# A change to a kernel

A Trainium2 kernel in raw Bass. Each change is traced through the code before it is run; then its result is given, and at the end why.

## The inputs

From the reference program:

~~~python
D_MODEL = 1024
BATCH = 1
SEQ = 512
DEPTH = 1
GRID_W = 64
CTX_LEN = 256
NA_HEADS = 8
NA_HEAD_DIM = 64
NA_WIDTH = NA_HEADS * NA_HEAD_DIM
NA_KH = 8
NA_KW = 16
NA_QB_W = 16
NA_KB_W = NA_QB_W + NA_KW
NA_NCB = GRID_W // NA_QB_W
HG_HEADS = 4
HG_DK = 128
HG_WIDTH = HG_HEADS * HG_DK
HG_CHUNK = 64
MIX_WIDTH = NA_WIDTH + HG_WIDTH
IN_COLS = 3 * NA_WIDTH + 5 * HG_WIDTH
PEER_HEADS = 8
PEER_NKEYS = 128
PEER_EXPERTS = PEER_NKEYS * PEER_NKEYS
PEER_TOPK = 16
PEER_DQ = 256
PEER_BLOCK = 128
N_MOD = 6
EPS = 1e-6
DEPTH_2 = 2
BLOCK = 128
RET_HEADS = 4
RET_DIM = 128
SB_HEADS = 8
SB_DIM = 64
DIFF_HEADS = 8
DIFF_DIM = 64
REL_BUCKETS = 32
REL_MAX_DIST = 128
D_FF = 2816
CONV_W = 3
ALPHA = (2 * DEPTH_2) ** 0.25
BETA = (8 * DEPTH_2) ** -0.25
LN_EPS = 1e-5
ROPE_BASE = 10000.0
RET_W = RET_HEADS * RET_DIM
SB_W = SB_HEADS * SB_DIM
EVEN_IN = 4 * RET_W + 3 * SB_W
EVEN_SPLITS = [RET_W, 2 * RET_W, 3 * RET_W, 4 * RET_W, 4 * RET_W + SB_W, 4 * RET_W + 2 * SB_W]
def setup_inputs(seed=0):
    out = dict(first_inputs(seed))
    for name, value in second_inputs(seed + 1).items():
        if name != "x":
            out[name + "_2"] = value
    return out
def setup_inputs(seed=0):
    import zlib
    import numpy as np
    out = dict(_drawn_inputs(seed))
    spreads = {}
    factors = {'b_mod': 4.555,
     'norm1': 4.495,
     'norm2': 13.128,
     'na_rpb': 8.0,
     'hg_lb': 4.556,
     'hg_norm': 5.717,
     'lam_q1_2': 8.0,
     'lam_k1_2': 8.0,
     'lam_q2_2': 42.44,
     'lam_k2_2': 33.528,
     'subln_g_2': 27.516,
     'conv_b_2': 6.339}
    for name, (base, spread) in spreads.items():
        noise = np.random.default_rng([zlib.crc32(name.encode()), seed]).standard_normal(out[name].shape)
        drawn = base * np.exp(spread * noise) if base else spread * noise
        out[name] = jnp.asarray(drawn.astype(out[name].dtype))
    for name, factor in factors.items():
        out[name] = (out[name] * factor).astype(out[name].dtype)
    return out
~~~

## The kernel

This version passes the check below. Parts that the changes do not touch are left out, as marked.

~~~python
from contextlib import ExitStack
import concourse.bass as bass
import numpy as np
from concourse import mybir
F32 = mybir.dt.float32
F32R = mybir.dt.float32r
U32 = mybir.dt.uint32
U8 = mybir.dt.uint8
ALU = mybir.AluOpType
ACT = mybir.ActivationFunctionType
AX = mybir.AxisListType
P = 128
D = 1024
KT = D // P
S = 512
C = 256
# ... lines 17 to 22 left out
HG_HEADS, HG_UNIT = 4, 128
# ... lines 24 to 28 left out
FT = D_FF // P
# ... lines 30 to 34 left out
LN_MIN = 2.0 ** -63
LN_EXP, SILU = "natural_log_exp_and_others", "silu_and_others"
# ... lines 37 to 66 left out
NORM_FROM = {name: KT * j for j, name in enumerate(("h1", "hc", "h2", "x2", "x3", "x4", "x5", "out"))}
PARAMS = [("norm1", KT), ("norm2", KT), ("norm_f", KT), ("b_mod", 48), ("hg_lb", 16), ("hg_norm", HG_HEADS),
# ... lines 69 to 75 left out
def build(nc, t):
    ctx = ExitStack()
    place = {}
    with ctx:
# ... lines 80 to 92 left out
        XL, XC = sb("XL", [P, KT, S]), sb("XC", [P, KT, C])
        HL, HC = sb("HL", [P, KT, S]), sb("HC", [P, KT, C])
# ... lines 95 to 105 left out
        PS = ctx.enter_context(nc.psum_tensor("PS", [P, 8 * 512], F32))
        PEER_UV = nc.dram_tensor("peer_uv", (NKEYS * NKEYS, 2 * D), F32, kind="Internal").ap()
        def bank(b, a=0, n=512):
            return PS[:, b * 512 + a:b * 512 + a + n]
        def ar(a, n):
            return AR[:, a:a + n]
        def par(name):
            a, n = PCOL[name]
            return PAR[:, a:a + n]
# ... lines 115 to 128 left out
        class Steps:
            def __init__(self, eng, s):
                self.eng, self.s, self.n = eng, s, 0
            def done(self, ins):
                ins.then_inc(self.s, 1)
                self.n += 1
            def wait(self):
                self.eng.wait_ge(self.s, self.n)
# ... lines 137 to 150 left out
        Z = [ar(12288, 3072), ar(15360, 3072)]
# ... lines 152 to 156 left out
        EW = ar(27648, 3072)
# ... lines 158 to 171 left out
        def rotary(eng, steps, src, dst, tmp):
            x1, x2 = (src.rearrange("p (n x) s -> p x n s", x=2)[:, x] for x in range(2))
            y1, y2 = (dst.rearrange("p (n x) s -> p x n s", x=2)[:, x] for x in range(2))
            cos, sin = (c.unsqueeze(1).to_broadcast([P, 2, S]) for c in (COS, SIN))
            ta, tb = (tmp[:, 1024 * j:1024 * j + 1024].rearrange("p (n s) -> p n s", n=2) for j in range(2))
            for y, c1, c2, op in ((y1, cos, sin, ALU.subtract), (y2, sin, cos, ALU.add)):
                eng.tensor_tensor(ta, x1, c1, ALU.mult)
                steps.done(eng.tensor_tensor(tb, x2, c2, ALU.mult))
                steps.wait()
                steps.done(eng.tensor_tensor(y, ta, tb, op))
                steps.wait()
# ... lines 183 to 188 left out
        BT = EW.rearrange("p (h k m) -> p h k m", h=NA_HEADS, k=NA_KH)
        HM = HLF[:, 3072:3584].bitcast(U8)
        MROWS = [ar(8192, 512), EW[:, 2048:2560], STAT[:]]
# ... lines 192 to 198 left out
        NA_STEPS = NA_HEADS // 2 * NCB
        HALVES = [slice(0, 64), slice(64, P)]
        NEGMAX, ROWSUM, ROWINV = (SMALL[:, 32 * j:32 * j + 32] for j in range(3))
        B = HLF[:, 0:3072]
# ... lines 203 to 208 stand in the diff
        Q2 = ar(6144, 2048).rearrange("p (a b) -> p a b", a=4)
        SCALL = ar(16384, 2048 * TT).rearrange("p (t a b) -> p t a b", t=TT, a=16)
        SC = [SCALL[:, j] for j in range(TT)]
        SC2 = ar(24576, 2048).rearrange("p (a b) -> p a b", a=16)
# ... lines 213 to 234 left out
        RO = EW[:, 0:2048].rearrange("p (a b) -> p a b", a=4)
        RSQ = HLF[:, 0:2048].rearrange("p (a b) -> p a b", a=4)
        RST = HLF[:, 2048:4096].rearrange("p (a b) -> p a b", a=4)
        SBL, SBP = [HLF[:, 0:SBW], EW[:, 0:SBW]], [HLF[:, SBW:2 * SBW], EW[:, SBW:2 * SBW]]
# ... lines 239 to 264 left out
        n1 = {"use": 0, **{k: sem(f"n1_{k}") for k in ("sq", "sum", "root", "scaled")}}
        rms_sems = {k: sem(f"rms_{k}") for k in ("res", "sq", "sum", "root", "scaled")}
        n2, nf = ({"use": j, **rms_sems} for j in range(2))
        ln_sems = {k: sem(f"ln_{k}") for k in ("res", "sq", "sum", "root", "scaled", "mean", "dev")}
        ln = [{"use": j, **ln_sems} for j in range(4)]
        def after(eng, s, key, n, per):
            eng.wait_ge(s[key], s["use"] * per + n)
        v_turned, eye_ready = sem("v_turned"), sem("eye_ready")
        proj = [sem(f"proj{j}_evacuated") for j in range(3)]
        na = {k: sem(f"na_{k}") for k in ("bias", "s", "max", "exp", "p", "t", "pt", "av", "o", "inv")}
        lb_ready = sem("lower_bound_ready")
        hg_sems = {k: sem(f"hg_{k}") for k in ("f", "lf", "ready", "qe", "at", "d", "e", "qk", "a", "p", "kd", "kt",
                                               "kz", "u")}
        hg = [{"use": d, **hg_sems} for d in range(2)]
# ... lines 279 to 292 left out
        up = [{"use": l, **up_sems} for l in range(2)]
# ... lines 294 to 296 left out
        def copy_rows(eng, i, done):
            rows, x = slice(COPY_ROWS * (i // 2), COPY_ROWS * (i // 2 + 1)), i % 2
# ... lines 299 to 301 left out
        def _(sp):
            sp.dma_start(XL[:], t["xl"]).then_inc(s_in, 16)
            sp.dma_start(PAR[:], t["par"]).then_inc(s_in, 16)
# ... lines 305 to 321 left out
        def _(pool):
# ... lines 323 to 329 left out
            for i in range(2 * NA_STEPS):
# ... lines 331 to 337 left out
                pool.tensor_tensor(NBM[i % 4].rearrange("p (k j) -> p k j", k=NA_KH), BT[:, h, :, QB - off:QB - off + KB],
                                   par("na_mask")[:, KB * b:KB * b + KB].unsqueeze(1).to_broadcast([P, NA_KH, KB]),
                                   ALU.add).then_inc(na["bias"], 1)
# ... lines 341 to 344 left out
            for d in range(2):
                s = hg[d]
                pool.memset(AT[d], 0.0).then_inc(s["at"], 1)
                after(pool, s, "ready", 1, 1)
                for y in range(14):
                    m, half = 1 << (y // 2), y % 2
                    if y >= 2:
                        after(pool, s, "qk", y - 1, 14)
                    bv = B[:, 1024 * half:1024 * half + 1024].rearrange("p (n m) -> p n m", m=2 * m)
                    ev = EW[:, 1024 * half:1024 * half + 1024].rearrange("p (n m) -> p n m", m=2 * m)
                    lo, hi = slice(0, m), slice(m, 2 * m)
                    n = 512 // m
                    qs, ks, ref = (hi, lo, bv[:, :, m - 1:m]) if d == 0 else (lo, hi, bv[:, :, m:m + 1])
# ... lines 358 to 368 stand in the diff
            pool.dma_start(KEYS, t["keys"]).then_inc(s_keys, 16)
            barrier(pool, 7)
            pool.wait_ge(uv_copied, 16 * (COPIES - NA_STEPS))
            pool.wait_ge(uv_copied_late, 16 * NA_STEPS)
            pool.wait_ge(chunk_used, FIRST["wq"] + 16)
            pool.wait_ge(pk_s, 16)
            for i, (tt, lo, hi) in enumerate(PARTS):
# ... lines 376 to 387 left out
            pool.wait_ge(proj[1], 8)
# ... lines 389 to 407 left out
        def _(pe):
# ... lines 409 to 412 left out
            def tile(xs, k, cols=slice(None)):
                return [x[:, k, cols] for x in xs]
            def tiles(c, n, xs, name, to, free, base=0, xs2=None, to2=None, follow=None, lead=None):
# ... lines 416 to 428 left out
                for i in range(together, n):
                    pe.wait_ge(w_split, nth_split(c + i) + 1)
                    b = base + i
                    if b >= 3:
                        if isinstance(free, dict):
                            after(pe, free, "res", b - 2, KT)
# ... lines 435 to 448 left out
            def token_tiles(c, stationary, first, free, base):
                if free is not None:
                    pe.wait_ge(free, base)
                for j in range(4):
                    pe.wait_ge(w_split, nth_split(c + j) + 1)
                    for i, (xs, cols) in enumerate(stationary):
# ... lines 455 to 460 left out
            def token_columns(n):
                return slice(P * n, P * n + P)
# ... lines 463 to 469 left out
            def add_up(b, x, k, s, ready, total):
                after(pe, s, ready, k + 1, KT)
# ... lines 472 to 492 left out
            main, side = (lambda i: bank(i % 3)), (lambda i: bank(3 + i % 3, 0, C))
            eyes = IDN_R[:].unsqueeze(1).to_broadcast([P, 4, P])
            def keep_clock(b, n):
                for _ in range(n):
                    pe.matmul(bank(b), IDN_R[:], eyes, start=True, stop=True)
# ... lines 498 to 501 left out
            total(1, SQ[:, 4096:6144].rearrange("p (k s) -> p k s", k=KT), None, C).then_inc(ctx_sum, 1)
# ... lines 503 to 508 left out
            keep_clock(5, 16)
            free = proj[0]
# ... lines 511 to 530 left out
            keep_clock(7, 8)
            barrier(pe, 2)
            def na_scores(t):
# ... lines 534 to 537 left out
                for x, r in enumerate(HALVES):
                    pe.matmul(bank(2 * (t % 2) + x, 256, 256), QT[r, pair, P * b:P * b + P], KC[r, pair, :],
                              start=True, stop=True)
                for x, r in enumerate(HALVES):
# ... lines 542 to 554 left out
            def na_values(t):
# ... lines 556 to 559 left out
                for j, w in enumerate((2 * b, 2 * b + 1, 8, 9)):
                    for x, r in enumerate(HALVES):
# ... lines 562 to 565 left out
            keep_clock(7, 6)
# ... lines 567 to 579 left out
            for d in range(2):
                s = hg[d]
                modulate(6)
                after(pe, s, "ready", 1, 1)
                for x in range(16):
                    half = x % 2
                    if x >= 2:
                        after(pe, s, "p", x - 1, 16)
                        after(pe, s, "qk", x - 1, 14)
                    for u in range(8):
                        a = (8 * half + u) * P
                        lhs, rhs = (Z[d], HQ) if x < 2 else (QK, QK)
                        mm = pe.matmul(PS[:, a:a + P], lhs[:, a:a + P], rhs[:, a:a + P], start=True, stop=True)
# ... lines 593 to 602 stand in the diff
                    mm.then_inc(s["kt"], 1)
                after(pe, s, "kz", 6, 6)
                for j in range(5):
                    for h in range(HG_HEADS):
                        u, n = unit(d, j, h)
                        mm = pe.matmul(bank(j, P * h, P), Z[d][:, u * P:u * P + P], IV[:, n, P * h:P * h + P],
# ... lines 609 to 611 left out
            for h in range(HG_HEADS):
# ... lines 613 to 621 left out
            for h in range(HG_HEADS):
# ... lines 623 to 628 left out
            keep_clock(1, 8)
            tiles(FIRST["out"], KT, MIXS, "mix1", main, n2, follow=rms(n2))
            passing(pe, 7)
            keep_clock(5, 22)
# ... lines 633 to 664 left out
            for k in range(KT):
                if k >= 3:
                    after(pe, nf, "res", k - 2, KT)
# ... lines 668 to 673 left out
            keep_clock(5, 13)
            free = proj[1]
# ... lines 676 to 680 left out
            keep_clock(7, 8)
            barrier(pe, 10)
            def rt_scores(t):
# ... lines 684 to 686 left out
                for x in range(2):
                    a = 2 * pair + x
                    for y, r in enumerate(HALVES):
# ... lines 690 to 715 left out
            keep_clock(0, 12)
            barrier(pe, 11)
            def sb_scores(h):
# ... lines 719 to 727 left out
                def diagonal(j):
                    score(j, SBK_TURNED, SBQ_TURNED, other, b, P * j, slice(P * j, P * j + P), j == 0)
                score(1, SBK, SBQ, own, b + 2, 0, slice(256, S), True)
                diagonal(0)
                score(0, SBK, SBQ, own, b + 1, 0, slice(128, S), True)
# ... lines 733 to 735 left out
                score(2, SBK, SBQ, own, b + 2, 256, slice(384, S), False).then_inc(st["z"], 1)
            def sb_weights(h):
# ... lines 738 to 741 left out
                def add(bb, at, n, lhs, a):
# ... lines 743 to 746 left out
                pe.matmul(bank(b, 0, 512), IDN_R[:], npast.unsqueeze(1).to_broadcast([P, 4, P]), start=False, stop=True,
                          skip_group_check=True)
                add(0, 0, 512, ntri, 0)
                add(1, 0, 384, ntri, 512)
                add(2, 0, 384, ntri, 896)
                add(1, 0, 384, none, 128)
                add(1, 128, 256, none, 896)
                add(1, 256, 128, none, 1152)
                add(2, 0, 256, none, 256)
                add(2, 128, 128, none, 1152)
                add(2, 256, 128, none, 384).then_inc(st["w"], 1)
# ... lines 758 to 836 left out
            keep_clock(4, 8)
# ... lines 838 to 842 left out
            def df_scores(i):
# ... lines 844 to 849 left out
                q, k = slice(P * ib, P * ib + P), slice(0, n)
                to = [bank(2 * (i % 2) + x, 0, n) for x in range(2)]
                for x in range(2):
                    for m, y in enumerate(STRIPS):
                        pe.matmul(to[x], IDN_R[:], y[h // 4][:, h % 4, S - n:S], start=(m == 0), stop=False)
                for a, b, last in ((DQH[:, h], DKH[h], False), (DQH[:, h], DKL[:, h], False), (DQL[:, h], DKH[h], True)):
                    for x in range(2):
                        r = slice(64 * x, 64 * x + 64)
                        mm = pe.matmul(to[x], a[r, q], b[r, k], start=False, stop=last)
# ... lines 859 to 877 left out
            for i in range(n_df + 3):
                if i < n_df:
                    df_scores(i)
                if i < 3:
                    keep_clock(6, 6)
# ... lines 883 to 898 left out
            keep_clock(0, 6)
            for h in range(2):
                turn_head(h)
            keep_clock(0, 8)
# ... lines 903 to 905 left out
            keep_clock(5, 15)
# ... lines 907 to 909 left out
        def _(act):
# ... lines 911 to 913 left out
            def root(out, src, scale, eps):
                steps.done(act.activation(out, src, ACT.Ln, scale=scale, bias=par(eps)))
                steps.wait()
                return act.activation(out, out, ACT.Exp, scale=-0.5)
            def rms(s, gain, shift, to):
                act.preload_act_table_set(LN_EXP)
                for k in range(KT):
                    after(act, s, "res", k + 1, KT)
                    act.activation(ar(S * k, S), XL[:, k, :], ACT.Square).then_inc(s["sq"], 1)
                after(act, s, "sum", 1, 1)
                root(STAT[:], bank(6), 1.0 / D, "eps").then_inc(s["root"], 1)
                scale(s, gain, shift, to)
            def scale(s, gain, shift, to):
                for k in range(KT):
                    after(act, s, "scaled", k + 1, KT)
                    act.activation(to[:, k, :], HL[:, k, :], ACT.Identity, scale=gain(k), bias=shift(k)).then_inc(norm_out, 1)
            def layer_norm(s, g, b):
                act.preload_act_table_set(LN_EXP)
                for k in range(KT):
                    after(act, s, "dev", k + 1, KT)
                    act.activation(ar(S * k, S), HL[:, k, :], ACT.Square).then_inc(s["sq"], 1)
                after(act, s, "sum", 1, 1)
                root(STAT[:], bank(7), 1.0 / D, "ln_eps").then_inc(s["root"], 1)
                scale(s, lambda k: g[:, k:k + 1], lambda k: b[:, k:k + 1], XL)
            def evacuate_rows(n, c, b):
                act.wait_ge(rows_clear, (1, 2, 2)[n])
                for q in range(4):
                    chunk(c + 4 * q + 3)
                    rows = slice(32 * q, 32 * q + 2)
                    act.activation(MROWS[n][rows, :], bank(b)[rows, :], ACT.Copy).then_inc(mod_rows, 1)
# ... lines 944 to 946 left out
            act.activation(CS[:], par("cc"), ACT.Silu).then_inc(cs_ready, 1)
            act.preload_act_table_set(LN_EXP)
# ... lines 949 to 951 left out
            root(SMALL[:], bank(1, 0, C), 1.0 / D, "eps").then_inc(ctx_root, 1)
# ... lines 953 to 960 left out
            free = proj[0]
            b = 0
            def done(ins):
                ins.then_inc(free, 1)
            for i in range(4):
                chunk(FIRST["q"] + i)
                done(act.activation(QT[:, i, :].rearrange("p (b r c) -> p r b c", b=NCB, r=ROWS),
                                    bank(b % 3).rearrange("p (r b c) -> p r b c", r=ROWS, b=NCB), ACT.Copy,
                                    scale=0.125))
                b += 1
            for i in range(4):
                chunk(FIRST["k"] + i)
                act.activation(KL[:, i, :], bank(b % 3), ACT.Copy)
                done(act.activation(KC[:, i, :], bank(3 + b % 3, 0, C), ACT.Copy))
                b += 1
            for i in range(4):
                chunk(FIRST["v"] + i)
                for w in range(NCB):
                    act.activation(VW[:, i, 2 * P * w:2 * P * w + 2 * P].rearrange("p (r j) -> p r j", r=ROWS),
                                   bank(b % 3).rearrange("p (r w) -> p r w", r=ROWS)[:, :, KC0[w]:KC0[w] + KB], ACT.Copy)
                done(act.activation(VC[:, i, :], bank(3 + b % 3, 0, C), ACT.Copy))
                b += 1
            for i in range(4):
                chunk(FIRST["hq"] + i)
                done(act.activation(HQ[:, 512 * i:512 * i + 512], bank(b % 3), ACT.Silu))
                b += 1
            for i in range(10):
# ... lines 988 to 993 stand in the diff
                    act.activation(Z[d][:, 512 * i:512 * i + 512], bank(b % 3), ACT.Sigmoid)
                    done(act.activation(Z[d][:, 2048 + C * i:2048 + C * i + C], bank(3 + b % 3, 0, C), ACT.Sigmoid))
                    b += 1
            chunk(FIRST["i"] + 3)
            for i in range(6):
                done(act.activation(IV[:, i, :], bank(i), ACT.Copy))
                b += 1
            for i in range(4):
# ... lines 1002 to 1007 stand in the diff
                    for x in range(2):
                        act.wait_ge(na["t"], 2 * t + x - 3)
                        if t >= 3:
                            act.wait_ge(na["av"], t - 2)
                        act.activation(NPT[x], bank(4 + x), ACT.Copy).then_inc(na["pt"], 1)
                if t < NA_STEPS:
                    for x in range(2):
# ... lines 1015 to 1017 left out
                            act.wait_ge(na["t"], i - 3)
                        act.activation(NP_[i % 4], bank(2 * (t % 2) + x), ACT.Exp, bias=NEGMAX[:, i:i + 1],
                                       accum_out=ROWSUM[:, i:i + 1]).then_inc(na["exp"], 1)
            barrier(act, 3)
# ... lines 1022 to 1047 stand in the diff
                act.activation(HLF[:, 2048 + 512 * h:2560 + 512 * h], bank(h), ACT.Square).then_inc(ho["sq"], 1)
            for h in range(HG_HEADS):
                act.wait_ge(ho["sum"], h + 1)
                root(EW[:, 512 * h:512 * h + 512], bank((4, 5, 1, 0)[h]), 1.0 / P, "eps").then_inc(ho["root"], 1)
            evacuate_rows(1, FIRST["mod2"], 6)
# ... lines 1053 to 1056 left out
            for i in range(16 + 2):
                if i < 16:
# ... lines 1059 to 1061 left out
                    act.activation(Q2[:, i % 4, :], bank(i % 3), ACT.Copy).then_inc(wq_evac, 1)
                if i >= 2:
                    q = i - 2
                    if q < 2 * TT:
                        tt, half = divmod(q, 2)
                        act.wait_ge(ht_full, q + 1)
                        act.activation(HT[:, tt, 512 * half:512 * half + 512], bank(3 + q % 3), ACT.Copy).then_inc(ht_evac, 1)
                    act.wait_ge(pk_s, q + 1)
                    act.activation(SCALL[:, :, q, :], bank(6 + q % 2).rearrange("p (t b) -> p t b", t=TT),
                                   ACT.Copy).then_inc(pk_sc, 1)
            def top_exp(i):
                lo, hi = PARTS[i][1:]
                act.wait_ge(pk_top, i + 1)
                act.activation(EXPV[:, lo:hi], EXPV[:, lo:hi], ACT.Exp).then_inc(pk_exp, 1)
            top_exp(0)
            for tt in range(TT):
                for j in range(0, SLOTS, 2):
# ... lines 1079 to 1081 left out
                    for i, (tile_of, lo, hi) in enumerate(PARTS):
# ... lines 1083 to 1087 left out
                    for x in range(2):
                        act.activation(WEIGHT[:, n + x:n + x + 1], GA[:, n + x:n + x + 1], ACT.Copy,
                                       scale=GATE[:, n + x:n + x + 1]).then_inc(weight_ready, 1)
                    for x in range(2):
# ... lines 1092 to 1094 left out
                        act.activation(DIAG[:, (n + x) % NDIAG, :], IDN[:], ACT.Copy,
                                       scale=WEIGHT[:, n + x:n + x + 1]).then_inc(diag_ready, 1)
                act.wait_ge(row_used, SLOTS * (tt + 1))
                for x in range(2):
                    act.activation(PO[:, tt, 512 * x:512 * x + 512], bank(2 * (tt % 2) + x), ACT.Copy).then_inc(po_evac, 1)
            barrier(act, 8)
            rms(nf, lambda k: par("norm_f")[:, k:k + 1], lambda k: 0.0, XL)
            barrier(act, 9)
            free = proj[1]
            b = 0
            for name, dst, func, by in (("rq", RQ, ACT.Copy, 1.0), ("rk", RK, ACT.Copy, 1.0), ("rg", RG, ACT.Silu, 1.0),
                                        ("sq", SBQ, ACT.Copy, 0.125), ("sk", SBK, ACT.Copy, 1.0)):
# ... lines 1107 to 1110 left out
            for name, dst, first in (("rv", RV, 4), ("sv", SV, 0)):
                chunk(FIRST[name] + 3)
                for i in range(TT):
                    act.activation(dst[:, i, :], bank(first + i), ACT.Copy).then_inc(free, 1)
            barrier(act, 10)
            act.preload_act_table_set(LN_EXP)
            for h in range(RET_HEADS):
                act.wait_ge(rt["av"], 2 * TT * (h // 2) + 2 * TT - 1 + h % 2)
                act.activation(RO[:, h, :], bank(3 + h % 2), ACT.Copy).then_inc(rt["o"], 1)
# ... lines 1120 to 1128 left out
            def sb_exp(h):
# ... lines 1130 to 1132 left out
                act.activation(SBA[h % 3][:, 0:512], bank(3 * (h % 2)), ACT.Exp)
                act.activation(tail(SBA[h % 3]), wide(3 * (h % 2) + 1), ACT.Exp).then_inc(st["a"], 1)
            for h in range(SB_HEADS):
# ... lines 1136 to 1141 left out
                steps.wait()
                steps.done(act.activation(x, x, ACT.Exp, scale=-1.0))
                steps.wait()
                act.activation(x, x, ACT.Ln, bias=par("one")).then_inc(st["l"], 1)
# ... lines 1146 to 1152 left out
            def ffn(l):
# ... lines 1154 to 1165 left out
                act.preload_act_table_set(SILU)
# ... lines 1167 to 1176 left out
            free = proj[2]
            b = 0
            for x in range(2):
                chunk(FIRST["dv"] + 4 * x + 3)
                for i in range(TT):
                    act.activation(DV[:, i, 512 * x:512 * x + 512], bank(4 - 4 * x + i), ACT.Copy).then_inc(dv_evac, 1)
            barrier(act, 15)
            act.wait_ge(df["lams"], 1)
            act.activation(LAMS[:, 2:4], bank(7, 0, 2), ACT.Exp).then_inc(df["lame"], 1)
# ... lines 1186 to 1189 left out
            for i in range(n_df + 4):
                if i < n_df:
# ... lines 1192 to 1195 left out
                    for x in range(2):
                        act.activation(DP[i % 3][x][:, 0:n], bank(2 * (i % 2) + x, 0, n), ACT.Exp,
                                       bias=DNM[:, 2 * i + x:2 * i + x + 1],
                                       accum_out=DRS[:, 2 * i + x:2 * i + x + 1]).then_inc(df["exp"], 1)
                if 2 <= i < n_df + 2:
# ... lines 1201 to 1205 left out
                    act.activation(DWT[k % 2][:, 0:n], bank(4 + k % 2, 0, n), ACT.Copy).then_inc(df["wt"], 1)
                if i >= 4:
                    k = i - 4
                    act.wait_ge(df["av"], k + 1)
                    act.activation(DO[:, k // TT, P * (k % TT):P * (k % TT) + P], bank(6 + k % 2, 0, P), ACT.Copy,
# ... lines 1211 to 1220 left out
        def _(dve):
            steps = Steps(dve, dve_step)
            def split_chunk(c, g=0, per=0):
# ... lines 1224 to 1228 left out
                dve.tensor_tensor(lo, x, hi.bitcast(F32), ALU.subtract).then_inc(w_split, 1)
            ahead = NSLOT - 1
            def first_chunks(name):
                for c in range(ahead):
                    split_chunk(FIRST[name] + c)
# ... lines 1234 to 1236 left out
            def split_tile(x, hi, lo, to, n=1):
                steps.done(dve.tensor_copy(hi, x))
                steps.wait()
                dve.tensor_tensor(lo, x, hi.bitcast(F32), ALU.subtract).then_inc(to, n)
# ... lines 1241 to 1246 left out
            def finish(s, src, name, x, parts):
                after(dve, s, "root", 1, 1)
# ... lines 1249 to 1255 left out
            def layer_norm(s, early, name, x, parts):
                after(dve, s, "mean", 1, 1)
                for k in range(KT):
                    dve.scalar_tensor_tensor(HL[:, k, :], bank(6), -1.0 / D, XL[:, k, :], ALU.mult,
                                             ALU.add).then_inc(s["dev"], 1)
# ... lines 1261 to 1270 left out
            def add_bias(n, b):
                a = 16 * n
                dve.wait_ge(mod_turned, n + 1)
                return dve.tensor_tensor(MOD[:, a:a + 16, :].rearrange("p (q j) x -> p q j x", q=4), turned_rows(b),
                                         par("b_mod")[:, a:a + 16].rearrange("p (q j) -> p q j", q=4).unsqueeze(3
                                         ).to_broadcast([P, 4, 4, 2]), ALU.add)
            first_chunks("q")
            add_bias(0, 6).then_inc(mod_ready, 1)
            dve.wait_ge(mod_ready, 1)
            dve.scalar_tensor_tensor(A1[:], MOD[:, 8:16, :], 1.0,
                                     par("norm1").unsqueeze(2).to_broadcast([P, KT, 2]), ALU.add, ALU.mult
                                     ).then_inc(mod_ready, 1)
            for k in range(KT):
                split_norm("h1", k, HL, H1S)
# ... lines 1285 to 1293 stand in the diff
                    for x in range(2):
                        i = 2 * t + x
                        dve.wait_ge(na["s"], i + 1)
                        dve.tensor_reduce(NEGMAX[:, i:i + 1], bank(2 * (t % 2) + x), AX.X, ALU.max,
# ... lines 1298 to 1304 left out
                        dve.tensor_scalar(NP_[k % 4], NP_[k % 4], ROWINV[:, k:k + 1], None, ALU.mult).then_inc(na["p"], 1)
                if t >= 3:
                    pair, b = divmod(t - 3, NCB)
                    dve.wait_ge(na["av"], t - 2)
                    dve.tensor_copy(MIX[:, pair, :].rearrange("p (r w) -> p r w", r=ROWS)[:, :, QB * b:QB * b + QB],
# ... lines 1310 to 1330 stand in the diff
                    dve.tensor_tensor_scan(turn(B[:, P * u:P * u + P]), ONES[:], turn(EW[:, P * u:P * u + P]), 0.0,
                                           ALU.mult, ALU.add)
                dve.tensor_scalar(Z[d], Z[d], -1.0, 1.0, ALU.mult, ALU.add).then_inc(s["ready"], 1)
                after(dve, s, "qe", 1, 2)
                dve.tensor_tensor(QE[d], QE[d], HQ, ALU.mult)
                after(dve, s, "at", 1, 1)
                def take(x):
                    lv, a = x // 2, 1024 * (x % 2)
                    after(dve, s, "a", x + 1, 16)
                    mask = HM[:, (8 * d + lv) * P:(8 * d + lv + 1) * P].unsqueeze(1).to_broadcast([P, 8, P])
                    dve.copy_predicated(AT[d][:, a:a + 1024].rearrange("p (u t) -> p u t", u=8), mask,
                                        PS[:, a:a + 1024].rearrange("p (u t) -> p u t", u=8)).then_inc(s["p"], 1)
                take(0)
                for y in range(14):
                    m, a = 1 << (y // 2), 1024 * (y % 2)
# ... lines 1346 to 1360 stand in the diff
                    upd = bank(j).rearrange("p (h v) -> p h v", h=HG_HEADS)
                    if j == 0:
                        steps.done(dve.tensor_copy(SS[d][:, :, slot(d, 0), :], upd))
                    else:
                        for h in range(HG_HEADS):
                            u = unit(d, j, h)[0]
                            steps.done(dve.scalar_tensor_tensor(SS[d][:, h, slot(d, j), :], SS[d][:, h, slot(d, j - 1), :],
                                                                EB[d][:, u:u + 1], upd[:, h, :], ALU.mult, ALU.add))
# ... lines 1369 to 1381 stand in the diff
                steps.done(add_bias(n, n + 2))
            steps.wait()
            steps.done(dve.scalar_tensor_tensor(A2[:].unsqueeze(2), MOD[:, 32:40, 0:1], 1.0, par("norm2").unsqueeze(2),
                                                ALU.add, ALU.mult))
            for k in range(KT):
# ... lines 1387 to 1389 left out
                dve.scalar_tensor_tensor(XL[:, k, :], bank(k % 3), MOD[:, 16 + k, 0:1], XL[:, k, :], ALU.mult,
                                         ALU.add).then_inc(n2["res"], 1)
            first_chunks("wq")
# ... lines 1393 to 1403 left out
            def first_keys(tt, queries, between):
# ... lines 1405 to 1410 left out
                steps.wait()
# ... lines 1412 to 1415 left out
                steps.wait()
# ... lines 1417 to 1419 left out
                steps.wait()
# ... lines 1421 to 1423 left out
                steps.wait()
            def best_pairs(i, between):
# ... lines 1426 to 1429 left out
                heads, cols = range(h0, h1), slice(lo, hi)
                both = slice(2 * lo, 2 * hi)
# ... lines 1432 to 1434 left out
                steps.done(dve.tensor_tensor(cand[:, h0:h1].rearrange("p h (a b) -> p h a b", a=TOPK),
                                             vv[:, :, 0, :].unsqueeze(3).to_broadcast(grid),
                                             vv[:, :, 1, :].unsqueeze(2).to_broadcast(grid), ALU.add))
                steps.wait()
# ... lines 1439 to 1442 left out
                steps.wait()
# ... lines 1444 to 1447 left out
                steps.wait()
# ... lines 1449 to 1451 left out
                steps.wait()
# ... lines 1453 to 1456 left out
                dve.tensor_tensor(by_head(EXPV), TOP[:, h0:h1], TOP[:, h0:h1, 0:1].to_broadcast([P, h1 - h0, TOPK]),
                                  ALU.subtract).then_inc(pk_top, 1)
                steps.wait()
                steps.done(dve.tensor_scalar(POSH[:, cols], POS[:, cols], 4, None, ALU.logical_shift_right))
                steps.done(dve.tensor_scalar(POSL[:, cols], POS[:, cols], 15, None, ALU.bitwise_and))
                steps.wait()
                steps.done(dve.tensor_copy(POSHF[:, cols], POSH[:, cols]))
                steps.done(dve.tensor_copy(POSLF[:, cols], POSL[:, cols]))
                steps.wait()
                ranks = par("iota").unsqueeze(1).to_broadcast([P, n, TOPK])
                keys = I16F.rearrange("p (h x a) -> p h x a", x=2, a=TOPK)[:, h0:h1]
                for e, rank in ((eq, POSHF), (eq2, POSLF)):
                    steps.done(dve.tensor_tensor(e.rearrange("p (n a) -> p n a", a=TOPK),
                                                 rank[:, cols].unsqueeze(2).to_broadcast([P, n, TOPK]), ranks, ALU.is_equal))
                    between(2)
                steps.wait()
                for x, e in enumerate((eq, eq2)):
                    ev = e.rearrange("p (h k a) -> p h k a", k=TOPK, a=TOPK)
                    steps.done(dve.tensor_tensor(ev, ev, keys[:, :, x, :].unsqueeze(2).to_broadcast(grid), ALU.mult))
                    between(2)
                steps.wait()
                for e, sel in ((eq, SEL1), (eq2, SEL2)):
                    steps.done(dve.tensor_reduce(sel[:, cols], e.rearrange("p (n a) -> p n a", a=TOPK), AX.X, ALU.add))
                    between(2)
                steps.wait()
                one = slice(SLOTS * tt + lo, SLOTS * tt + hi)
                dve.scalar_tensor_tensor(IDX[:, one], SEL1[:, cols], float(NKEYS), SEL2[:, cols], ALU.mult,
                                         ALU.add).then_inc(pk_idx, 1)
# ... lines 1485 to 1487 left out
                steps.done(dve.tensor_reduce(total, by_head(EXPV), AX.X, ALU.add))
                steps.wait()
                steps.done(dve.reciprocal(total, total))
                steps.wait()
                dve.tensor_tensor(GATE[:, one].rearrange("p (h k) -> p h k", k=TOPK), by_head(EXPV),
                                  total.unsqueeze(2).to_broadcast([P, h1 - h0, TOPK]), ALU.mult).then_inc(gate_ready, 1)
# ... lines 1494 to 1509 left out
            for k in range(KT):
                dve.wait_ge(po_t, k + 1)
                dve.scalar_tensor_tensor(XL[:, k, :], bank(k % 3), MOD[:, 40 + k, 0:1], XL[:, k, :], ALU.mult,
                                         ALU.add).then_inc(nf["res"], 1)
            first_chunks("rq")
# ... lines 1515 to 1520 left out
            dve.wait_ge(proj[1], 4)
# ... lines 1522 to 1533 left out
            for h in range(RET_HEADS):
                dve.wait_ge(rt["sum"], h + 1)
                dve.scalar_tensor_tensor(RO[:, h, :], bank(h), -1.0 / P, RO[:, h, :], ALU.mult, ALU.add
                                         ).then_inc(rt["dev"], 1)
            for h in range(RET_HEADS):
                dve.wait_ge(rt["root"], h + 1)
                steps.done(dve.tensor_tensor(RO[:, h, :], RO[:, h, :], RST[:, h, :], ALU.mult))
                steps.wait()
# ... lines 1542 to 1550 left out
            for h in range(SB_HEADS):
# ... lines 1552 to 1555 left out
                steps.wait()
                diag = x[:, 0:512].rearrange("p (n s) -> p n s", n=4)
                dve.tensor_tensor(diag, diag, PAST.unsqueeze(1).to_broadcast([P, 4, P]), ALU.mult).then_inc(st["read"], 1)
# ... lines 1559 to 1579 left out
            def ffn(l, *norm):
                u, cw, c0 = up[l], PCOL["conv_w"][0] + 3 * 2 * FT * l, FIRST[f"up{l}"]
                def pair(g, j):
                    for x in (2 * j, 2 * j + 1):
                        split_chunk(c0 + x + ahead, g, BLK)
                        dve.wait_ge(u["c"], g * BLK + (2 * FT * l + x + 1))
                        dve.scalar_tensor_tensor(HL[:, x, 1:S], bank(x % 4, 0, S - 1),
                                                 PAR[:, bass.ds(g * BLK + (cw + 2 * FT + x), 1)], HL[:, x, 1:S],
                                                 ALU.mult, ALU.add).then_inc(u["half"], 1)
                        dve.wait_ge(u["half"], g * BLK + (2 * FT * l + x + 1))
                        dve.scalar_tensor_tensor(HL[:, x, 2:S], bank(x % 4, 0, S - 2),
                                                 PAR[:, bass.ds(g * BLK + (cw + x), 1)], HL[:, x, 2:S],
                                                 ALU.mult, ALU.add).then_inc(u["evac"], 1)
# ... lines 1593 to 1598 left out
                    dve.tensor_tensor(lo, x, hi.bitcast(F32), ALU.subtract).then_inc(u["act"], 1)
# ... lines 1600 to 1604 left out
                def ready(k):
                    last = FT * k + FT - 1
                    if last % BLK == BLK - 1:
                        dve.wait_ge(chunk_used, FIRST[f"down{l}"] + last // BLK + 1)
# ... lines 1609 to 1619 left out
            for c in range(16):
# ... lines 1621 to 1623 left out
                if c >= 8 + DLATE:
                    dve.tensor_copy(DK[:, h, :], bank(c % 3)).then_inc(proj[2], 1)
                else:
                    hi, lo = (DKH[h], DKL[:, h, :]) if c >= 8 else (DQH[:, h, :], DQL[:, h, :])
                    steps.done(dve.tensor_scalar(hi, bank(c % 3), by, None, ALU.mult))
                    steps.wait()
                    dve.scalar_tensor_tensor(lo, bank(c % 3), by, hi.bitcast(F32), ALU.mult, ALU.subtract
                                             ).then_inc(proj[2], 1)
# ... lines 1632 to 1642 left out
            for i in range(n_df + 5):
# ... lines 1644 to 1649 left out
                if 1 <= i <= n_df:
# ... lines 1651 to 1653 left out
                    steps.wait()
                    r1 = DRI[:, 2 * k + 1:2 * k + 2]
                    steps.done(dve.scalar_tensor_tensor(r1, r1, NLAM, DRS[:, 2 * k:2 * k + 1], ALU.mult, ALU.mult))
                    steps.wait()
                    p0, p1 = (DP[k % 3][x][:, 0:P * (k % TT + 1)] for x in range(2))
                    dve.scalar_tensor_tensor(p0, p1, r1, p0, ALU.mult, ALU.add).then_inc(df["w"], 1)
# ... lines 1660 to 1678 left out
            for h in range(DIFF_HEADS):
# ... lines 1680 to 1682 left out
                steps.wait()
# ... lines 1684 to 1795 left out
~~~

## The check

Each version is built for the chip and then run in the instruction-level simulator with its race detector on. The run must end, and the outputs must be finite and agree with the reference within bounds. A version can fail by a data race, a semaphore race, a deadlock, NaN or inf, wrong values, a read of memory that it has not written, or a refusal by the build. The simulator fills memory that was never written with NaN and refuses most reads of bytes that still belong to an earlier tile.

## Change 1, to the kernel above

~~~diff
--- before.py
+++ after.py
@@ -203,6 +203,7 @@
         QE, AT, QK = [ar(0, 2048), ar(2048, 2048)], [ar(4096, 2048), ar(6144, 2048)], ar(8192, 2048)
         SS = [x.rearrange("p (h n v) -> p h n v", h=HG_HEADS, n=TT) for x in (XCF, HCF)]
         EB = [SMALL[:, 128 + 24 * d:152 + 24 * d] for d in range(2)]
+        HG_BLOCKS = (4, 5, 0, 1, 2, 3)
         LB, OML = SMALL[:, 176:184], SMALL[:, 184:192]
         HT = ar(0, 4096).rearrange("p (a b) -> p a b", a=TT)
         KEYS = ar(4096, 2048).rearrange("p (a b) -> p a b", a=16)
@@ -358,11 +359,14 @@
                     ref = ref.to_broadcast([P, n, m])
                     pool.tensor_tensor(ev[:, :, qs], bv[:, :, qs], ref, ALU.subtract)
                     pool.tensor_tensor(ev[:, :, ks], ref, bv[:, :, ks], ALU.subtract).then_inc(s["d"], 1)
-                after(pool, s, "qk", 14, 14)
                 bu, last = B.rearrange("p (u s) -> p u s", u=24), (P - 1 if d == 0 else 0)
-                pool.tensor_tensor(EW.rearrange("p (u s) -> p u s", u=24),
-                                   bu[:, :, last:last + 1].to_broadcast([P, 24, P]), bu,
-                                   ALU.subtract).then_inc(s["d"], 1)
+                eu = EW.rearrange("p (u s) -> p u s", u=24)
+                for n, b in enumerate(HG_BLOCKS):
+                    if n in (2, 4):
+                        after(pool, s, "qk", 13 if n == 2 else 14, 14)
+                    u = slice(4 * b, 4 * b + 4)
+                    pool.tensor_tensor(eu[:, u], bu[:, u, last:last + 1].to_broadcast([P, 4, P]), bu[:, u],
+                                       ALU.subtract).then_inc(s["d"], 1)
                 barrier(pool, 4 + d)
             pool.memset(MROWS[1], 0.0).then_inc(rows_clear, 1)
             barrier(pool, 6)
@@ -593,10 +597,13 @@
                     mm.then_inc(s["a"], 1)
                     if x % 2 == 1:
                         modulate(1)
-                keep_clock(5, 24)
-                after(pe, s, "kd", 1, 1)
-                after(pe, s, "p", 16, 16)
-                for b in range(6):
+                keep_clock(5, 6)
+                for n, b in enumerate(HG_BLOCKS):
+                    if n == 2:
+                        after(pe, s, "p", 16, 16)
+                    if 2 <= n < 5:
+                        keep_clock(3, 2)
+                    after(pe, s, "kd", n + 1, 6)
                     for j in range(4):
                         a = 512 * b + P * j
                         mm = pe.transpose(PS[:, a:a + P], EW[:, a:a + P], IDN[:])
@@ -988,6 +995,8 @@
                 act.wait_ge(v_turned, i + 1)
                 done(act.activation(V[:, i, :], bank(b % 3), ACT.Copy))
                 b += 1
+            act.wait_ge(lb_ready, 1)
+            act.activation(LB, LB, ACT.Sigmoid).then_inc(lb_ready, 1)
             for d, name in enumerate(("zf", "zb")):
                 for i in range(4):
                     chunk(FIRST[name] + i)
@@ -1002,6 +1011,7 @@
                 chunk(FIRST["g"] + i)
                 done(act.activation(G[:, i, :], bank(b % 3), ACT.Silu))
                 b += 1
+            act.preload_act_table_set(LN_EXP)
             barrier(act, 2)
             for t in range(NA_STEPS + 2):
                 if t >= 2:
@@ -1022,26 +1032,28 @@
             for d in range(2):
                 s = hg[d]
                 if d == 0:
-                    act.wait_ge(lb_ready, 1)
-                    act.activation(LB, LB, ACT.Sigmoid).then_inc(lb_ready, 1)
-                after(act, s, "f", 1, 1)
-                act.activation(EW, EW, ACT.Ln).then_inc(s["lf"], 1)
+                    act.activation(EW, Z[0], ACT.Ln).then_inc(s["lf"], 1)
                 after(act, s, "ready", 1, 1)
                 act.activation(QE[d], B[:, 0:2048], ACT.Exp).then_inc(s["qe"], 1)
                 last = P - 1 if d == 0 else 0
                 act.activation(EB[d].unsqueeze(2), B.rearrange("p (u s) -> p u s", u=24)[:, :, last:last + 1],
                                ACT.Exp).then_inc(s["qe"], 1)
                 for y in range(14):
-                    after(act, s, "d", y + 1, 15)
+                    after(act, s, "d", y + 1, 20)
                     e = EW[:, 1024 * (y % 2):1024 * (y % 2) + 1024]
                     act.activation(e, e, ACT.Exp).then_inc(s["e"], 1)
-                after(act, s, "d", 15, 15)
-                act.activation(EW, EW, ACT.Exp).then_inc(s["e"], 1)
-                for b in range(6):
-                    after(act, s, "kt", b + 1, 6)
-                    act.activation(Z[d][:, 512 * b:512 * b + 512], bank(b), ACT.Copy).then_inc(s["kz"], 1)
+                for n in range(6 + 2):
+                    if n < 6:
+                        after(act, s, "d", 15 + n, 20)
+                        e = EW[:, 512 * HG_BLOCKS[n]:512 * HG_BLOCKS[n] + 512]
+                        act.activation(e, e, ACT.Exp).then_inc(s["e"], 1)
+                    if n >= 2:
+                        b = HG_BLOCKS[n - 2]
+                        after(act, s, "kt", n - 1, 6)
+                        act.activation(Z[d][:, 512 * b:512 * b + 512], bank(b), ACT.Copy).then_inc(s["kz"], 1)
+                if d == 0:
+                    act.activation(EW, Z[1], ACT.Ln).then_inc(s["lf"], 1)
                 barrier(act, 4 + d)
-            act.preload_act_table_set(LN_EXP)
             for h in range(HG_HEADS):
                 act.wait_ge(ho["o"], h + 1)
                 act.activation(HLF[:, 512 * h:512 * h + 512], bank(h), ACT.Copy)
@@ -1285,9 +1297,24 @@
             for k in range(KT):
                 split_norm("hc", k, HC, HCS)
             barrier(dve, 1)
+            lb0 = par("hg_lb")
+            dve.tensor_tensor(LB, lb0[:, 0:8], lb0[:, 8:16], ALU.subtract).then_inc(lb_ready, 1)
             chunks("q", ahead)
             for name in ("k", "v", "hq", "zf", "zb", "i", "g"):
                 chunks(name)
+            dve.wait_ge(lb_ready, 2)
+            steps.done(dve.tensor_scalar(OML, LB, -1.0, 1.0, ALU.mult, ALU.add))
+            dve.wait_ge(proj[0], 34)
+            steps.wait()
+            for d in range(2):
+                for h in range(HG_HEADS):
+                    c = HG_HEADS * d + h
+                    for a, n in ((512 * h, 512), (2048 + C * h, C)):
+                        steps.done(dve.tensor_scalar(Z[d][:, a:a + n], Z[d][:, a:a + n], OML[:, c:c + 1],
+                                                     LB[:, c:c + 1], ALU.mult, ALU.add))
+            steps.wait()
+            for d in range(2):
+                dve.tensor_scalar(Z[d], Z[d], LN_MIN, None, ALU.max)
             barrier(dve, 2)
             for t in range(NA_STEPS + 3):
                 if t < NA_STEPS:
@@ -1310,21 +1337,9 @@
                                     bank(6 + (t - 3) % 2, 0, P).rearrange("p (r w) -> p r w", r=ROWS)
                                     ).then_inc(na["o"], 1)
             barrier(dve, 3)
-            lb0 = par("hg_lb")
-            dve.tensor_tensor(LB, lb0[:, 0:8], lb0[:, 8:16], ALU.subtract).then_inc(lb_ready, 1)
-            dve.wait_ge(lb_ready, 2)
-            steps.done(dve.tensor_scalar(OML, LB, -1.0, 1.0, ALU.mult, ALU.add))
             dve.wait_ge(masks_ready, 1)
             for d in range(2):
                 s = hg[d]
-                steps.wait()
-                for h in range(HG_HEADS):
-                    c = HG_HEADS * d + h
-                    for a, n in ((512 * h, 512), (2048 + C * h, C)):
-                        steps.done(dve.tensor_scalar(Z[d][:, a:a + n], Z[d][:, a:a + n], OML[:, c:c + 1],
-                                                     LB[:, c:c + 1], ALU.mult, ALU.add))
-                steps.wait()
-                dve.tensor_scalar(EW, Z[d], LN_MIN, None, ALU.max).then_inc(s["f"], 1)
                 after(dve, s, "lf", 1, 1)
                 turn = (lambda x: x) if d == 0 else (lambda x: x[:, ::-1])
                 for u in range(24):
@@ -1346,15 +1361,18 @@
                     view = lambda x: x[:, a:a + 1024].rearrange("p (n m) -> p n m", m=2 * m)
                     lo, hi = slice(0, m), slice(m, 2 * m)
                     qs, ks = (hi, lo) if d == 0 else (lo, hi)
-                    after(dve, s, "e", y + 1, 15)
+                    after(dve, s, "e", y + 1, 20)
                     after(dve, s, "a", y + 1, 16)
                     dve.tensor_tensor(view(QK)[:, :, qs], view(EW)[:, :, qs], view(HQ)[:, :, qs], ALU.mult)
                     dve.tensor_tensor(view(QK)[:, :, ks], view(EW)[:, :, ks], view(Z[d])[:, :, ks],
                                       ALU.mult).then_inc(s["qk"], 1)
                     take(y + 1)
-                take(15)
-                after(dve, s, "e", 15, 15)
-                dve.tensor_tensor(EW, EW, Z[d], ALU.mult).then_inc(s["kd"], 1)
+                for n, b in enumerate(HG_BLOCKS):
+                    if n == 2:
+                        take(15)
+                    e, z = (x[:, 512 * b:512 * b + 512] for x in (EW, Z[d]))
+                    after(dve, s, "e", 15 + n, 20)
+                    dve.tensor_tensor(e, e, z, ALU.mult).then_inc(s["kd"], 1)
                 after(dve, s, "qe", 2, 2)
                 for j in range(5):
                     after(dve, s, "u", j + 1, 5)
@@ -1369,13 +1387,13 @@
                     steps.wait()
                 barrier(dve, 4 + d)
             split_mix(*range(4))
-            first_chunks("out")
             for h in range(HG_HEADS):
                 o, r = HLF[:, 512 * h:512 * h + 512], EW[:, 512 * h:512 * h + 512]
                 dve.wait_ge(ho["root"], h + 1)
                 steps.done(dve.tensor_tensor(o, o, r, ALU.mult))
                 steps.wait()
                 dve.scalar_tensor_tensor(MIX[:, 4 + h, :], o, par("hg_norm")[:, h:h + 1], G[:, h, :], ALU.mult, ALU.mult)
+            first_chunks("out")
             barrier(dve, 6)
             split_mix(*range(4, KT))
             for n in (1, 2):
~~~

### Trace

1. The diff, in order:
- `HG_BLOCKS = (4, 5, 0, 1, 2, 3)`, a new name.
- Pool: the last subtraction over `EW` becomes six blocks of 512 columns; `d` goes from 15 to 20 increments per direction.
- PE: transposes go block by block after `kd` 1..6; `keep_clock(5, 6)`, plus `keep_clock(3, 2)` at n = 2, 3, 4.
- Act: the `LB` sigmoid moves before zf; a table preload moves before barrier 2; Ln reads `Z[d]` and writes `EW`; exps and copies go by block; Ln for d = 1 moves to the end of d = 0.
- DVE: `LB`, `OML`, the affine on `Z` and the clamp move before barrier 2; `kd` goes by block; `take(15)` moves to n = 2; `first_chunks("out")` moves down.

2. Lifetime of `LB`/`OML`. They are `SMALL[:, 176:192]`. The context root writes all of `SMALL` before barrier 1, and the new DVE write follows `barrier(dve, 1)`. The attention then uses `SMALL` 0:96 (three slices of 32), and `EB` is 128:176. No printed user touches 176:192. `lb_ready` runs 0, 1 (DVE), act waits 1 and makes it 2, DVE waits 2. Each value has one possible incrementer.

3. Is `dve.wait_ge(proj[0], 34)` the right count? Act increments q 4, k 4, v 4, hq 4 = 16; ten `V` copies give 26; zf and zb give 34. The 34th is the last context sigmoid of `Z[1]`. Each first sigmoid, which has no increment, precedes one with an increment on the same engine; the Trainium skill (PSUM page) calls the ScalarE queue strict FIFO. The later `IV` and `G` increments only push the value up to 44, so 34 exactly covers both `Z`.

4. Can that wait deadlock? Act needs `lb_ready` 1, made by DVE before any q chunk. PE needs weight splits, and DVE has issued all of them through "g" before `wait_ge(lb_ready, 2)`. Nothing PE or act needs before barrier 2 stands behind DVE's wait. It closes.

5. Values. The affine is `steps.done` for every slice: h = 0 covers 0:512 and 2048:2304, h = 3 covers 1536:2048 and 2816:3072, so all 3072 columns. `steps.wait()` precedes the clamp, and before the affine it also covers `OML`. Previously the clamp went to `EW` and left `Z` alone; now `Z` is at least 2^-63. `1 - Z` rounds to 1 for either tiny value in fp32, so the keys agree. The clamp has no increment before `barrier(dve, 2)`. The body of `barrier` is left out; in the old code `MIX[:, 4 + h]` was likewise written without an increment directly before `barrier(dve, 6)` and read after it. Barriers 2 and 3 separate the clamp from the Ln, with many DVE operations that signal in between.

6. `EW` for d = 0: act writes Ln into all of `EW` after barrier 3; the `BT` reads by pool are before it. DVE writes `Z[0] = 1 - Z[0]` only after `lf` 1, so the Ln read has ended.

7. `EW` for d = 1, written at the end of d = 0. Who may still read or write it? Act has waited `kt` 6, so PE has read all six blocks. Those followed `kd` 6, DVE's last use, which followed `e` 20 and pool's `d` 20. The state update reads banks, `EB` and `SS`; the state matmuls read `Z[0]` and `IV`. `lf` becomes 2, and DVE for d = 1 waits 1*1+1 = 2. `Z[1]` is rewritten only after that wait. It closes.

8. Pool against the level loop. Levels use `EW` 0:2048: even y 0:1024, odd y 1024:2048. n = 0, 1 write blocks 4, 5, columns 2048:3072, last read by the DVE scans before `ready`, which pool waited for. n = 2, 3 write 0:1024; last user is y = 12, whose `qk` increment is 13, and the wait is 13. n = 4, 5 write 1024:2048; last user y = 13, `qk` 14, wait 14. The `qk` increment follows `e` y+1, so act's exps are covered too. Block b covers units 4b..4b+3, columns 512b..512b+511; shape [P, 4, P] on both sides.

9. Counts: `d` 14 + 6 = 20, awaited as 15 + n up to 20 with per 20; d = 1 waits 21..40. `e` 14 + 6 = 20, per 20 likewise. `kd` six, awaited n + 1 with per 6. `kt` n - 1 is 1..6. `kz` six, and PE waits 6. They agree for both directions.

10. PSUM. Level scores fill banks 0-3. PE n = 0, 1 write banks 4, 5 while `take(15)` may read banks 2, 3: different banks. `keep_clock(5, 6)` precedes the bank 5 transposes in PE order and nobody reads bank 5 then. At n = 2 `p` 16 is awaited before `keep_clock(3, 2)`, so `take(15)` has left bank 3. The n = 4 clocking of bank 3 precedes the n = 5 transposes into it. Act's copies read banks 4, 5, 0, 1, 2, 3 after `kt` for each, and PE writes a different one then. The state matmul into bank 0 waits `kz` 6.

11. `Z[d]` writes by act: block 4 is written after `kt` 1, hence after `kd` 1 read it; DVE's later products touch other blocks. Block 0 follows `kt` 3, thus `kd` 3 and every earlier QK product. PE's `Z` reads at x < 2 finished before `a` 2. No overlap remains.

12. Is there a cycle? DVE n = 0 needs `e` 15, from `d` 15, which needs no new wait. PE `a` 16 needs `p` 14 and `qk` 14, both before `kd`. Act n = 2 needs `d` 17 (`qk` 13), issues the exp, then waits `kt` 1, from `kd` 1. DVE n = 2 needs `a` 16, issued before PE's `kd` wait. PE n = 2 needs `p` 16, then `kd` 3, from `e` 17, already issued. Act n = 4 needs `qk` 14, then `kt` 3. The last trips n = 6, 7 need only `kt` 5, 6. It moves forward throughout.

13. `first_chunks("out")` after the `MIX` loop: split order is the same, and the printed use of "out" is after the `ho` sums. The line of PE's barrier 6 is left out, but `tiles(FIRST["out"]` stands after both head loops, so no `ho["root"]` depends on those splits. Table sets: the Ln, Exp, Copy and Square that follow keep the preloaded set, and the Trainium skill (ScalarE page) says the back end puts in needed loads.

14. The riskiest new access is act's early `act.activation(EW, Z[1], ACT.Ln)`; `after(act, s, "kt", n - 1, 6)` at n = 7 closes it. The blocked `EW` writes are closed by `qk` 13 and 14. No fault has appeared, so the forecast is a pass, with the unseen barrier and loader lines as the remaining doubt.

Verdict before the run: it passes the check (chance of passing: 88 in 100).

### Result

The version passed the check. It also gave the right result on a Trainium2 chip.

## Why change 1 passed

A near version failed with a data race:

~~~text
PsumBankConflict: PSUM bank conflict (core 0): DVE READ(PS) and the earlier PE WRITE(PS) both use PSUM bank 3, partitions 0-31, and nothing orders them: the earlier instruction is PE instruction #2013 and engine DVE is only synchronized with PE instructions through #2002.
Prior Instruction I-5073 :  PE Matmult out=[dt.float32@PS_set+1536:[[4096, 128], [1, 512]]] in=[dt.float32r@IDN_R_set:[[128, 128], [0, 4], [1, 128]], dt.float32r@IDN_R_set:[[128, 128], [1, 128]]] start_tensor_calc=True stop_tensor_calc=True tile_size=(128, 128) tile_position=(0, 0) 
[cut]
~~~

From that version to this one:

~~~diff
--- before.py
+++ after.py
@@ -598,5 +598,5 @@
                     if x % 2 == 1:
                         modulate(1)
-                keep_clock(3, 6)
+                keep_clock(5, 6)
                 for n, b in enumerate(HG_BLOCKS):
                     if n == 2:
~~~

The tightest place is the clocking that PE issues after its last score matmuls. DVE's `take(15)` reads `PS[:, a:a + 1024]` with a = 1024, which is banks 2 and 3. For x = 15 PE has waited only for `p` 14, so nothing yet orders PE behind that read.

The passing version writes bank 5 there, `keep_clock(5, 6)`, which none of the takes reads. Its first write of bank 3 after the scores is `keep_clock(3, 2)`, and that stands after `after(pe, s, "p", 16, 16)` in the n == 2 trip; the transposes into bank 3 come later still, at n == 5.

The near version had `keep_clock(3, 6)` before the loop. The message names a PE matmul of `IDN_R` at PS+1536, the start of bank 3, as instruction #2013, with DVE synchronized only through #2002. That earlier point is likely the matmul that raised `a` to 16, and the DVE read is likely `take(15)`. The message prints no DVE instruction.

The deciding rule comes from the message: two engines on one bank and quadrant need an order. The PSUM page of the Trainium skill states the same hazard for the chip.

The trace in hindsight. The forecast was right. Step 10 decided it: it puts `take(15)` on banks 2 and 3, the first clocking on bank 5, and `p` 16 ahead of `keep_clock(3, 2)`. The near run confirms that this bank choice matters.

No step's conclusion is found false. Step 4 is loose in saying `lb_ready` 1 comes before any q chunk: `first_chunks("q")` stands before it, and only `chunks("q", ahead)` after it, which does not change the argument. The recounts hold: `proj[0]` 16 + 10 + 8 = 34, `d` and `e` 14 + 6 = 20, `qk` 13 and 14 for the blocks at n = 2 and n = 4.

Steps 2, 5 and 6 rested on barrier code that is left out, and step 13 on left-out PE lines. The pass settles these doubts for the checker, and the correct chip result is consistent with them. It does not show how the barrier orders the clamp that has no increment.

To carry over. When filler matmuls are placed or moved, check that their PSUM bank has no read by another engine still outstanding at that point, counting the semaphore value PE has actually waited for.
